# A change to a kernel

A Trainium2 kernel in Tile for eight cores. Each change is traced through the code before it is run; then its result is given, and at the end why.

## The inputs

From the reference program:

~~~python
D_MODEL = 1024
BATCH = 1
SEQ = 256
DEPTH = 2
N_MIXERS = 2
N_SUB = 3
EPS = 1e-6
HG_KDIM = 128
HG_HEADS = D_MODEL // HG_KDIM
HG_VDIM = D_MODEL // HG_HEADS
HG_F = HG_HEADS * HG_KDIM
HG_CHUNK = 64
GM_FFN = 6 * D_MODEL
GM_HALF = GM_FFN // 2
GM_GROUPS = 8
GM_GDIM = GM_HALF // GM_GROUPS
GM_CHUNK = 128
D_FF = ((8 * D_MODEL // 3 + 127) // 128) * 128
N_HGRN = (DEPTH + 1) // 2
N_GMLP = DEPTH // 2
kernel_name = "hybrid_hgrn2_gmlp_macaron_adaln"
_drawn_inputs = setup_float32
def setup_float32(seed: int = 0) -> dict:
    key = jax.random.key(0)
    ks = jax.random.split(key, 24)
    f32 = jnp.float32
    def nrm(k, shape, s):
        return s * jax.random.normal(k, shape, f32)
    return {
        "x": nrm(ks[0], (BATCH, SEQ, D_MODEL), 1.0),
        "c": nrm(ks[1], (BATCH, D_MODEL), 1.0),
        "ada_w": nrm(ks[2], (DEPTH, D_MODEL, 3 * N_SUB * D_MODEL), 0.5 * D_MODEL ** -0.5),
        "ada_b": nrm(ks[3], (DEPTH, 3 * N_SUB * D_MODEL), 0.02),
        "norm_pre": 1.0 + nrm(ks[4], (DEPTH, N_SUB, D_MODEL), 0.02),
        "norm_post": 1.0 + nrm(ks[5], (DEPTH, N_SUB, D_MODEL), 0.02),
        "ffn_w_in": nrm(ks[6], (DEPTH, 2, D_MODEL, 2 * D_FF), D_MODEL ** -0.5),
        "ffn_w_out": nrm(ks[7], (DEPTH, 2, D_FF, D_MODEL), D_FF ** -0.5),
        "hg_w_in": nrm(ks[8], (N_HGRN, D_MODEL, 2 * HG_F + 2 * D_MODEL), D_MODEL ** -0.5),
        "hg_w_out": nrm(ks[9], (N_HGRN, D_MODEL, D_MODEL), D_MODEL ** -0.5),
        "hg_out_norm": 1.0 + nrm(ks[10], (N_HGRN, HG_VDIM), 0.02),
        "hg_lb": nrm(ks[11], (DEPTH + 1, HG_F), 0.1),
        "gm_w_in": nrm(ks[12], (N_GMLP, D_MODEL, GM_FFN), D_MODEL ** -0.5),
        "gm_b_in": nrm(ks[13], (N_GMLP, GM_FFN), 0.02),
        "gm_ln_g": 1.0 + nrm(ks[14], (N_GMLP, GM_HALF), 0.02),
        "gm_ln_b": nrm(ks[15], (N_GMLP, GM_HALF), 0.02),
        "gm_w_s": nrm(ks[16], (N_GMLP, GM_GROUPS, GM_CHUNK, GM_CHUNK), GM_CHUNK ** -0.5),
        "gm_b_s": 1.0 + nrm(ks[17], (N_GMLP, GM_GROUPS, GM_CHUNK), 0.02),
        "gm_w_out": nrm(ks[18], (N_GMLP, GM_HALF, D_MODEL), GM_HALF ** -0.5),
    }
def setup_float32(seed=0):
    import zlib
    import numpy as np
    out = dict(_drawn_inputs(seed))
    spreads = {}
    factors = {'norm_pre': 4.254,
     'norm_post': 5.616,
     'hg_out_norm': 7.929,
     'hg_lb': 8.0,
     'gm_b_in': 8.0,
     'gm_ln_g': 8.0,
     'gm_ln_b': 8.0,
     'gm_b_s': 8.0}
    for name, (base, spread) in spreads.items():
        noise = np.random.default_rng([zlib.crc32(name.encode()), seed]).standard_normal(out[name].shape)
        drawn = base * np.exp(spread * noise) if base else spread * noise
        out[name] = __import__('jax').numpy.asarray(drawn.astype(out[name].dtype))
    for name, factor in factors.items():
        out[name] = (out[name] * factor).astype(out[name].dtype)
    return out
def setup_inputs():
    return {k: jnp.asarray(v).astype(jnp.bfloat16) for k, v in setup_float32(0).items()}
~~~

## The kernel

This version passes the check below.

~~~python
import ml_dtypes
import numpy as np
import concourse.bass as bass
from concourse import mybir
BF = mybir.dt.bfloat16
F32 = mybir.dt.float32
I32 = mybir.dt.int32
ACTF = mybir.ActivationFunctionType
OP = mybir.AluOpType
AX = mybir.AxisListType
ALL = ("core_a", "core_b", "hbm")
EPS = 1e-6
RSQRT_MAGIC = float(0x5F3759DF)
NCH = 8
FF = 352
KT = (128, 128, 96)
GC = 384
BIG = 2.0 ** 62
WINDOW = 3
FREE = 14
def input_shard_spec():
    return {
        "c": (None, ALL),
        "ada_w": (None, ALL, None),
        "ffn_w_out": (None, None, ALL, None),
        "hg_w_out": (None, ALL, None),
        "hg_lb": (None, ALL),
        "gm_ln_g": (None, ALL),
        "gm_ln_b": (None, ALL),
        "gm_w_s": (None, ALL, None, None),
        "gm_b_s": (None, ALL, None),
        "gm_w_out": (None, ALL, None),
    }
def _tables():
    n = 128
    t = np.arange(n)[None, :]
    s = np.arange(n)[:, None]
    G = np.zeros((n, 9, n), np.float32)
    M = np.zeros((n, 8, n), np.float32)
    for l in range(7):
        L = 2 << l
        same = (t // L) == (s // L)
        mid = (t // L) * L + L // 2
        right = t >= mid
        G[:, l] = np.where(right, (s >= mid) & (s <= t), (s > t) & (s < mid)) & same
        M[:, l] = same & right & (s < mid)
    G[:, 7] = s > t
    G[:, 8] = s <= t
    M[:, 7] = s == t
    ident = np.eye(n, dtype=np.float32)
    tri = (s <= t).astype(np.float32)
    stat = (t // 8 == s // 8) / 1024.0
    tab = np.concatenate([ident, tri, stat, G.reshape(n, -1), M.reshape(n, -1)], axis=1)
    return tab.astype(ml_dtypes.bfloat16)
def kernel(tc, ins, outs):
    nc = tc.nc
    x, out = ins["x"], outs[0]
    pid = nc.sync.partition_id()
    tab_d = nc.inline_tensor(_tables(), name="tables")
    E = mybir.EngineType
    pe, act, dve, pool, sp = nc.tensor, nc.scalar, nc.vector, nc.gpsimd, nc.sync
    with (
        tc.sbuf_pool(name="cst", bufs=1) as cp,
        tc.sbuf_pool(name="wts", bufs=1) as wp,
        tc.sbuf_pool(name="xch", bufs=1) as xp,
        tc.sbuf_pool(name="wk", bufs=2) as wk,
        tc.psum_pool(name="ps", bufs=1) as pp,
    ):
        a2a = [[xp.tile([128, 8, 128], BF, name=f"a2a{s}{h}") for h in range(2)] for s in range(6)]
        agb = [[xp.tile([128, 8, NCH, 16], BF, name=f"ag{s}{h}") for h in range(2)] for s in range(6)]
        modb = [xp.tile([128, 8, 24], F32, name=f"mod{i}") for i in range(6)]
        ag0 = [xp.tile([128, 8, NCH, 16], BF, name=f"agx{h}") for h in range(2)]
        lnst = [xp.tile([128, 8, 3], F32, name=f"lnst{h}") for h in range(2)]
        shared = [t[:] for p in a2a for t in p] + [t[:] for p in agb for t in p]
        shared += [t[:] for t in modb + ag0 + lnst]
        with (
            tc.collective(replica_groups=[list(range(8))], shared_outs=shared, sems=34) as cc,
            tc.manual_schedule(engines={E.PE, E.Activation, E.DVE, E.Pool, E.SP}),
        ):
            sems = list(cc.sems)
            last = [None]
            def mm(*a, **k):
                last[0] = pe.matmul(*a, **k)
            def tr(*a, **k):
                last[0] = pe.transpose(*a, **k)
            def send(dst, src, **pat):
                sem = sems.pop()
                inc = cc.remote_dma_broadcast_einops(dst, src, remote_sem=sem, **pat)
                cc.wait_inc(sem, inc, acquire=[dst])
            flow = []
            queue = []
            def bulk(dst, src):
                if lazy[0]:
                    queue.append((dst, src))
                    return
                d = sp.dma_start(out=dst, in_=src)
                if len(flow) >= WINDOW and len(flow) > FREE:
                    tc.add_manual_dep(d.ins, flow[-WINDOW].ins.name, mybir.DependencyInfo(
                        mybir.DependencyClass.Sync, mybir.DependencyReason.DATA), reason="load window")
                flow.append(d)
            lazy = [False]
            def pump(n):
                for dst, src in queue[:n]:
                    d = sp.dma_start(out=dst, in_=src)
                    tc.add_manual_dep(d.ins, last[0].ins.name, mybir.DependencyInfo(
                        mybir.DependencyClass.Sync, mybir.DependencyReason.DATA), reason="load pace")
                del queue[:n]
            ada = {}
            def load_ada(i, eng=None):
                ada[i] = wp.tile([128, 3072], BF, name=f"ada{i}", tag="ada", bufs=3)
                src = ins["ada_w"][i // 3, :, (i % 3) * 3072:(i % 3 + 1) * 3072]
                if eng is not None:
                    eng.dma_start(out=ada[i][:], in_=src)
                else:
                    for k in range(4):
                        bulk(ada[i][:, k * 768:(k + 1) * 768], src[:, k * 768:(k + 1) * 768])
            load_ada(0, act)
            c_sb = cp.tile([128, 1], BF, name="c_sb")
            sp.dma_start(out=c_sb[:], in_=ins["c"][0].rearrange("(p o) -> p o", o=1))
            tab = cp.tile([128, 384 + 17 * 128], BF, name="tab")
            sp.dma_start(out=tab[:, 0:384], in_=tab_d[:, 0:384])
            xo = cp.tile([128, 2, 128], BF, name="xo")
            for h in range(2):
                sp.dma_start(out=xo[:, h, :], in_=x[0, bass.ds(pid * 16 + h * 128, 16), :].rearrange("t (c d) -> (t c) d", d=128))
            prm = cp.tile([96, 128], BF, name="prm")
            sp.dma_start(out=prm[0:48, :], in_=ins["norm_pre"].rearrange("l s (c d) -> (l s c) d", d=128))
            sp.dma_start(out=prm[48:96, :], in_=ins["norm_post"].rearrange("l s (c d) -> (l s c) d", d=128))
            adab = [cp.tile([72, 128], BF, name=f"adab{l}") for l in range(2)]
            sp.dma_start(out=adab[0][:], in_=ins["ada_b"][0].rearrange("(c d) -> c d", d=128))
            lbn = cp.tile([128, 3, 128], BF, name="lbn")
            sp.dma_start(out=lbn[:], in_=ins["hg_lb"].rearrange("(o a) b -> o a b", o=1).broadcast_to([128, 3, 128]))
            w_in = {}
            w_out = {}
            def load_ffn(i):
                l, j = i // 2, i % 2
                wi = wp.tile([128, NCH, 2, FF], BF, name=f"wi{i}", tag="wi", bufs=2)
                for q in range(4 if i == 0 else 0):
                    a, k = q // 2, q % 2 * 4
                    bulk(wi[:, k:k + 4, a, :], ins["ffn_w_in"][l, j, k * 128:(k + 4) * 128, a * 8 * FF:(a + 1) * 8 * FF]
                         .rearrange("(k p) e -> p k e", p=128)[:, :, bass.ds(pid * FF, FF)])
                for k in range(NCH if i > 0 else 0):
                    bulk(wi[:, k], ins["ffn_w_in"][l, j, k * 128:(k + 1) * 128, :]
                         .rearrange("p (a e) -> p a e", a=2)[:, :, bass.ds(pid * FF, FF)])
                w_in[i] = wi
                wo = wp.tile([128, 3, 1024], BF, name=f"wo{i}", tag="wo", bufs=2)
                for k in range(3):
                    for q in range(2):
                        bulk(wo[0:KT[k], k, q * 512:(q + 1) * 512], ins["ffn_w_out"][l, j, k * 128:k * 128 + KT[k], q * 512:(q + 1) * 512])
                w_out[i] = wo
            load_ffn(0)
            sp.dma_start(out=adab[1][:], in_=ins["ada_b"][1].rearrange("(c d) -> c d", d=128))
            onm = cp.tile([128, 1], BF, name="onm")
            sp.dma_start(out=onm[:], in_=ins["hg_out_norm"][0].rearrange("(p o) -> p o", o=1))
            load_ada(1)
            hwi = wp.tile([128, NCH, 4, 128], BF, name="hwi")
            for k in range(NCH):
                bulk(hwi[:, k], ins["hg_w_in"][0, k * 128:(k + 1) * 128, :]
                     .rearrange("p (f e) -> p f e", f=4)[:, :, bass.ds(pid * 128, 128)])
            for q in range(2):
                n = 17 * 64
                bulk(tab[:, 384 + q * n:384 + (q + 1) * n], tab_d[:, 384 + q * n:384 + (q + 1) * n])
            hwo = wp.tile([128, 1024], BF, name="hwo")
            bulk(hwo[:], ins["hg_w_out"][0])
            gbu = cp.tile([3, 128], BF, name="gbu")
            sp.dma_start(out=gbu[:], in_=ins["gm_b_in"][0, bass.ds(pid * GC, GC)].rearrange("(a b) -> a b", b=128))
            gbv = cp.tile([1, GC], BF, name="gbv")
            sp.dma_start(out=gbv[:], in_=ins["gm_b_in"][:, bass.ds(pid * GC + 8 * GC, GC)])
            glg = cp.tile([128, GC], BF, name="glg")
            sp.dma_start(out=glg[:], in_=ins["gm_ln_g"].broadcast_to([128, GC]))
            glb = cp.tile([1, GC], BF, name="glb")
            sp.dma_start(out=glb[:], in_=ins["gm_ln_b"][:, :])
            gws = cp.tile([128, 128], BF, name="gws")
            sp.dma_start(out=gws[:], in_=ins["gm_w_s"][0, 0])
            gbs = cp.tile([1, 128], BF, name="gbs")
            sp.dma_start(out=gbs[:], in_=ins["gm_b_s"][0])
            lazy[0] = True
            load_ada(2)
            load_ffn(1)
            load_ada(3)
            load_ffn(2)
            load_ada(4)
            gwi = wp.tile([128, NCH, 2, GC], BF, name="gwi")
            for k in range(NCH):
                bulk(gwi[:, k], ins["gm_w_in"][0, k * 128:(k + 1) * 128, :]
                     .rearrange("p (a e) -> p a e", a=2)[:, :, bass.ds(pid * GC, GC)])
            gwo = wp.tile([128, 3, 1024], BF, name="gwo")
            for k in range(3):
                for q in range(2):
                    bulk(gwo[:, k, q * 512:(q + 1) * 512], ins["gm_w_out"][0, k * 128:(k + 1) * 128, q * 512:(q + 1) * 512])
            load_ada(5)
            load_ffn(3)
            ident = tab[:, 0:128]
            tri = tab[:, 128:256]
            Gt = tab[:, 384:384 + 9 * 128]
            Mt = tab[:, 384 + 9 * 128:384 + 17 * 128].rearrange("p (l t) -> p l t", t=128)
            onesV = cp.tile([128, 128], BF, name="onesV")
            dve.memset(onesV[:], 1.0 / 128)
            ones1 = cp.tile([128, 128], BF, name="ones1")
            dve.memset(ones1[:], 1.0)
            epsc = cp.tile([128, 1], F32, name="epsc")
            dve.memset(epsc[:], EPS)
            nhalf = cp.tile([128, 1], F32, name="nhalf")
            dve.memset(nhalf[:], -0.5)
            def act_tables(name):
                act.preload_act_table_set(name)
            SILU, LN_EXP, GELU = "silu_and_others", "natural_log_exp_and_others", "gelu_apprx_tanh_and_others"
            identf = cp.tile([128, 128], F32, name="identf")
            statf = cp.tile([128, 128], F32, name="statf")
            act_tables(LN_EXP)
            ce = cp.tile([128, 1], F32, name="ce")
            act.activation(ce[:], c_sb[:], ACTF.Exp, scale=-1.0)
            dve.tensor_scalar(ce[:], ce[:], 1.0, None, OP.add)
            dve.reciprocal(ce[:], ce[:])
            cond = cp.tile([128, 1], BF, name="cond")
            dve.tensor_tensor(cond[:], ce[:], c_sb[:], OP.mult)
            dve.tensor_copy(statf[:], tab[:, 256:384])
            dve.tensor_copy(identf[:], ident)
            def warm(dst, n):
                for _ in range(n):
                    mm(dst, ident, ident, start=True, stop=True)
            def idle(q, n):
                warm(pp.tile([128, 128], F32, name="ps_w", tag=f"y{q}")[:], n)
            def ada_mm(i):
                ps = pp.tile([128, 24], F32, name="ps_ada", tag="st")
                for j in range(24):
                    mm(ps[:, j:j + 1], ada[i][:, j * 128:(j + 1) * 128], cond[:], start=True, stop=True)
                sb = wk.tile([128, 24], F32, name="ada_sb")
                act.copy(sb[:], ps[:])
                send(modb[i][:], sb[:], repeat="R p f -> S p R f")
            def rows_to_cols(src, rows, name, tag="st"):
                ps = pp.tile([128, rows], BF, name="ps_rt", tag=tag)
                tr(ps[:], src, tab[0:rows, 0:rows])
                sb = cp.tile([128, rows], F32, name=name)
                dve.tensor_copy(sb[:], ps[:])
                return sb
            coefs = {}
            def mods_dve(i):
                eng = dve if i == 0 else pool
                red = wk.tile([128, 24], F32, name="mods_r")
                dve.tensor_reduce(red[:], modb[i][:].rearrange("p r j -> p j r"), AX.X, OP.add)
                m = cp.tile([128, 24], F32, name=f"mods{i}")
                eng.tensor_tensor(m[:], red[:], adabT[i // 3][:, (i % 3) * 24:(i % 3 + 1) * 24], OP.add)
                ac = wk.tile([128, 2, NCH], F32, name="ac")
                eng.tensor_scalar(m[:, 8:16], m[:, 8:16], 1.0, None, OP.add)
                eng.tensor_tensor(ac[:, 0, :], m[:, 8:16], prmT[:, i * 8:i * 8 + 8], OP.mult)
                eng.tensor_tensor(ac[:, 1, :], m[:, 16:24], prmT[:, 48 + i * 8:56 + i * 8], OP.mult)
                coefs[i] = [ac, m[:, 0:8]]
            def mods_bc(i):
                ac = coefs[i][0]
                acb = wk.tile([128, 2, 16, NCH], F32, name="acb", tag="acb", bufs=1)
                pool.tensor_copy(acb[:], ac[:].unsqueeze(2).broadcast_to([128, 2, 16, NCH]))
                coefs[i].append(acb)
            def mods_pe(i):
                acb = coefs[i][2]
                ps = pp.tile([128, 2, 128], F32, name="ps_ac", tag="st")
                for j in range(2):
                    mm(ps[:, j, :], acb[:, j].rearrange("p t c -> p (t c)"), identf[:], start=True, stop=True)
                tb = wk.tile([128, 2, 128], F32, name="act")
                act.copy(tb[:], ps[:])
                coefs[i] = (tb[:, 0, :], coefs[i][1], tb[:, 1, :])
            def bc_ch(ap):
                return ap.unsqueeze(2).broadcast_to([128, NCH, 16])
            def row_sq(src, ss):
                jk = wk.tile([128, 128], BF, name="c_sq")
                act.activation(jk[:], src, ACTF.Square, accum_out=ss)
            def tok_mean(ss, n, name):
                ps = pp.tile([128, n], F32, name="ps_st", tag="st")
                mm(ps[:], statf[:], ss, start=True, stop=True)
                return ps
            def rsqrt(v, name):
                y = wk.tile([128, 1], F32, name=name)
                pool.tensor_tensor(y[:], v, nhalf[:], OP.pow)
                return y
            h_now = {}
            def publish(s, h, hb):
                buf = agb[s][h] if s >= 0 else ag0[h]
                send(buf[:], hb, repeat="R p c t -> S p R c t")
                h_now[h] = lambda ch: buf[:, :, ch, :]
            def contig(s, h, hc):
                dve.tensor_copy(hc[:].rearrange("p c (r t) -> p r c t", t=16), agb[s][h][:])
            adabT = [None, None]
            xres = [cp.tile([128, 128], F32, name=f"xres{h}") for h in range(2)]
            ss0 = [wk.tile([128, 1], F32, name="c_s0") for h in range(2)]
            for h in range(2):
                row_sq(xo[:, h, :], ss0[h][:])
            ada_mm(0)
            vsq = [[cp.tile([128, 1], F32, name=f"vsq{h}{q}") for q in range(2)] for h in range(2)]
            r0 = []
            for h in range(2):
                ps = pp.tile([128, 1], F32, name="ps_r0", tag=f"o{h}")
                mm(ps[:], statf[:], ss0[h][:], start=True, stop=True)
                dve.tensor_scalar(vsq[h][0][:], ps[:], EPS, None, OP.add)
                r0.append(rsqrt(vsq[h][0][:], "r0"))
            prmT = rows_to_cols(prm[:], 96, "prmT")
            adabT[0] = rows_to_cols(adab[0][:], 72, "adabT0")
            half = prmT[:, 48:96].rearrange("p (l s c) -> p l s c", l=2, s=3)
            for j in (0, 2):
                dve.tensor_scalar(half[:, :, j, :], half[:, :, j, :], 0.5, None, OP.mult)
            xr, pt0 = [], []
            for h in range(2):
                xr.append(wk.tile([128, 128], BF, name="c_hs"))
                act.activation(xr[h][:], xo[:, h, :], ACTF.Copy, scale=r0[h][:])
                pt0.append(pp.tile([128, 128], F32, name="ps_pt", tag=f"y{h}"))
                mm(pt0[h][:], xr[h][:], ident, start=True, stop=True)
            hg_keep = {}
            mods_dve(0)
            for h in range(2):
                pt = pt0[h][:].rearrange("p (t c) -> p c t", t=16)
                ha = wk.tile([128, NCH, 16], F32, name="c_xa")
                dve.tensor_tensor(ha[:], pt, bc_ch(coefs[0][0][:, 0, :]), OP.mult)
                hb = wk.tile([128, NCH, 16], BF, name="c_hb")
                dve.tensor_tensor(hb[:], ha[:], bc_ch(coefs[0][1]), OP.add)
                publish(-1, h, hb[:])
            lb_max = cp.tile([128, 128], F32, name="lb_mx")
            dve.tensor_tensor(lb_max[:], lbn[:, 0, :], lbn[:, 1, :], OP.max)
            dve.tensor_tensor(lb_max[:], lb_max[:], lbn[:, 2, :], OP.max)
            lb_e = cp.tile([128, 3, 128], F32, name="lb_e")
            dve.tensor_tensor(lb_e[:], lbn[:], lb_max[:].unsqueeze(1).broadcast_to([128, 3, 128]), OP.subtract)
            act.activation(lb_e[:], lb_e[:], ACTF.Exp)
            hg_keep["e"] = lb_e
            act_tables(SILU)
            mods_bc(0)
            for h in range(2):
                dve.tensor_copy(xres[h][:], xo[:, h, :])
            evac = [None]
            def emit_out(s, h, lhs, rhs, parts):
                po = [pp.tile([128, 4, 128], F32, name="ps_o", tag=f"o{b}") for b in range(2)]
                src = wk.tile([128, 8, 16, NCH], BF, name="a2a_src")
                n = len(parts)
                def unit(kt):
                    for b in range(2):
                        for d in range(4):
                            mm(po[b][:, d, :], lhs(kt, b * 4 + d), rhs(kt), start=(kt == 0 and d == 0), stop=(kt == n - 1 and d == 3), skip_group_check=True)
                        if kt < n - 1:
                            continue
                        o_v = po[b][:].rearrange("p c (s t) -> p s t c", t=16)
                        s_v = src[:, :, :, b * 4:b * 4 + 4]
                        if b == 0:
                            dve.tensor_copy(s_v, o_v)
                        else:
                            evac[0] = act.copy(s_v, o_v)
                    if kt == n - 1:
                        send(a2a[s][h][:], src[:].rearrange("p s t c -> p s (t c)"), rearrange="R p S f -> S p R f")
                return [lambda kt=kt: unit(kt) for kt in range(n)]
            def ffn_units(i, s, h):
                hv = h_now[h]
                hid = [wk.tile([128, 128], BF, name=f"hid{j}") for j in range(3)]
                pab = [None] * 3
                def w_unit(j, ab):
                    n = KT[j]
                    if ab == 0:
                        pab[j] = pp.tile([128, 2, 128], F32, name="ps_ab", tag=f"ab{j}")
                    p = pab[j]
                    if j == 0 and ab == 0:
                        warm(p[:, 0, :], 26 if s == 0 and h == 0 else 4)
                    for k in range(NCH):
                        mm(p[0:n, ab, :], w_in[i][:, k, ab, j * 128:j * 128 + n], hv(k), start=(k == 0), stop=(k == NCH - 1))
                def post(j):
                    n, p = KT[j], pab[j]
                    e = wk.tile([128, 128], F32, name="f_e")
                    act.activation(e[0:n, :], p[0:n, 0, :], ACTF.Silu)
                    dve.tensor_tensor(hid[j][0:n, :], e[0:n, :], p[0:n, 1, :], OP.mult)
                o = emit_out(s, h, lambda kt, ch: w_out[i][0:KT[kt], kt, ch * 128:(ch + 1) * 128],
                             lambda kt: hid[kt][0:KT[kt], :], KT)
                u = {f"{'ab'[ab]}{j}": (lambda j=j, ab=ab: w_unit(j, ab)) for j in range(3) for ab in range(2)}
                u.update({f"p{j}": (lambda j=j: post(j)) for j in range(3)})
                u.update({f"w{j}": o[j] for j in range(3)})
                return u
            def hg_setup_b():
                e = hg_keep["e"]
                sm = cp.tile([128, 128], F32, name="lb_s")
                dve.tensor_tensor(sm[:], e[:, 0, :], e[:, 1, :], OP.add)
                dve.tensor_tensor(sm[:], sm[:], e[:, 2, :], OP.add)
                dve.reciprocal(sm[:], sm[:])
                lb = cp.tile([128, 128], F32, name="lb_n")
                dve.tensor_tensor(lb[:], e[:, 0, :], sm[:], OP.mult)
                oml = cp.tile([128, 128], F32, name="oml_n")
                dve.tensor_scalar(oml[:], lb[:], -1.0, 1.0, OP.mult, OP.add)
                lbh = cp.tile([128, 128], BF, name="lb_h")
                dve.tensor_copy(lbh[:], oml[:])
                lbl = cp.tile([128, 128], BF, name="lb_l")
                dve.tensor_tensor(lbl[:], oml[:], lbh[:], OP.subtract)
                hg_keep["hl"] = (lb, lbh, lbl)
            def hg_setup_c():
                lb, lbh, lbl = hg_keep["hl"]
                ps = pp.tile([128, 128], F32, name="ps_lb", tag="st")
                mm(ps[:, 0:1], lbh[:], ident[:, 0:1], start=True, stop=False)
                mm(ps[:, 0:1], lbl[:], ident[:, 0:1], start=False, stop=True)
                omt = cp.tile([128, 1], F32, name="omt")
                dve.tensor_copy(omt[:], ps[:, 0:1])
                onf = cp.tile([128, 1], F32, name="onf")
                dve.tensor_copy(onf[:], onm[:])
                hg_keep["c"] = (lb, omt, onf)
                adabT[1] = rows_to_cols(adab[1][:], 72, "adabT1")
            def hg_units(s, h):
                lb, omt, onf = hg_keep["c"]
                t = {}
                hv = h_now[h]
                def u_hc():
                    t["hc"] = wk.tile([128, NCH, 128], BF, name="h_contig")
                    contig(s - 1, h, t["hc"])
                def u_nat():
                    pfi = pp.tile([128, 2, 128], F32, name="ps_fi", tag="ab0")
                    for k in range(NCH):
                        mm(pfi[:], t["hc"][:, k, :], hwi[:, k, 1:3, :], start=(k == 0), stop=(k == NCH - 1))
                    e = wk.tile([128, 128], F32, name="hg_e", tag="b6")
                    act.activation(e[:], pfi[:, 0, :], ACTF.Exp, scale=-1.0)
                    dve.tensor_scalar(e[:], e[:], BIG, None, OP.min)
                    r = wk.tile([128, 128], F32, name="hg_r", tag="b7")
                    dve.tensor_tensor(r[:], e[:], lb[:], OP.mult)
                    ln1 = wk.tile([128, 128], F32, name="hg_ln1", tag="f_e")
                    act.activation(ln1[:], e[:], ACTF.Ln, bias=1.0)
                    act.activation(r[:], r[:], ACTF.Ln, bias=1.0)
                    t.update(r=r, ln1=ln1, pfi=pfi)
                def u_nat2():
                    r, ln1, pfi = t["r"], t["ln1"], t["pfi"]
                    ln = wk.tile([128, 128], F32, name="hg_ln")
                    dve.tensor_tensor(ln[:], r[:], ln1[:], OP.subtract)
                    hi = wk.tile([128, 128], BF, name="hg_hi")
                    dve.tensor_copy(hi[:], ln[:])
                    lo = wk.tile([128, 128], BF, name="hg_lo")
                    dve.tensor_tensor(lo[:], ln[:], hi[:], OP.subtract)
                    t.update(hi=hi, lo=lo)
                def u_v():
                    v = cp.tile([128, 128], BF, name=f"hg_v{h}")
                    act.copy(v[:], t["pfi"][:, 1, :])
                    t["v"] = v
                def u_tr(j):
                    if j == 0:
                        t["pq"] = pp.tile([128, 3, 128], F32, name="ps_qfg", tag="ab1")
                        t["e3"] = wk.tile([128, 3, 128], F32, name="hg_e3", tag="b3")
                        warm(t["pq"][:, 0, :], 8 if h == 0 else 0)
                    pq, e = t["pq"], t["e3"]
                    col = (0, 1, 3)[j]
                    for k in range(NCH):
                        mm(pq[:, j, :], hwi[:, k, col, :], hv(k), start=(k == 0), stop=(k == NCH - 1))
                    act.activation(e[:, j, :], pq[:, j, :], ACTF.Exp, scale=1.0 if j == 1 else -1.0)
                def u_r3(a, b):
                    e = t["e3"][:, a:b, :]
                    dve.tensor_scalar(e, e, BIG, None, OP.min)
                    if a == 0:
                        t["r3"] = wk.tile([128, 3, 128], F32, name="hg_r3", tag="b5")
                    r = t["r3"][:, a:b, :]
                    act.activation(r, e, ACTF.Ln, bias=1.0)
                    act.activation(r, r, ACTF.Exp, scale=-1.0)
                def u_arg():
                    pa = [pp.tile([128, 4, 128], F32, name="ps_arg", tag=f"o{b}") for b in range(2)]
                    for b in range(2):
                        for q, w in enumerate((t["hi"], t["lo"])):
                            if b == 0:
                                mm(pa[0][:], w[:], Gt[:, 0:512], start=(q == 0), stop=(q == 1))
                            else:
                                mm(pa[1][:, 0:3, :], w[:], Gt[:, 512:896], start=(q == 0), stop=False, skip_group_check=True)
                                mm(pa[1][:, 3, :], w[:], Gt[:, (7 + h) * 128:(8 + h) * 128], start=False, stop=(q == 1), skip_group_check=True)
                    t["pa"] = pa
                def u_E(b):
                    if b == 0:
                        t["E"] = wk.tile([128, 8, 128], BF, name="hg_E", tag="b0")
                    act.activation(t["E"][:, b * 4:b * 4 + 4, :], t["pa"][b][:], ACTF.Exp)
                def u_qkg():
                    r, pq = t["r3"], t["pq"]
                    kq = wk.tile([128, 2, 128], BF, name="hg_kq")
                    dve.tensor_scalar(kq[:, 0, :], r[:, 1, :], omt[:, 0:1], None, OP.mult)
                    dve.tensor_tensor(kq[:, 1, :], r[:, 0, :], pq[:, 0, :], OP.mult)
                    t.update(kq=kq, kT=kq[:, 0, :], qT=kq[:, 1, :])
                def u_g():
                    r, pq = t["r3"], t["pq"]
                    gT = wk.tile([128, 128], F32, name="hg_gT")
                    dve.scalar_tensor_tensor(gT[:], pq[:, 2, :], onf[:], r[:, 2, :], OP.mult, OP.mult)
                    t["gT"] = gT
                def u_x(b):
                    Ex = t["E"]
                    if b == 0:
                        t["x"] = wk.tile([128, 2, 8, 128], BF, name="hg_x", tag="b1")
                        t["kx"], t["qx"] = t["x"][:, 0], t["x"][:, 1]
                        if h == 0:
                            hg_keep["kx"], hg_keep["v"] = t["kx"], t["v"]
                    sl = slice(b * 4, b * 4 + 4)
                    dve.tensor_tensor(t["x"][:, :, sl, :], Ex[:, sl, :].unsqueeze(1).broadcast_to([128, 2, 4, 128]),
                                      t["kq"][:].unsqueeze(2).broadcast_to([128, 2, 4, 128]), OP.mult)
                def u_sc(b):
                    if b == 0:
                        t["P"] = wk.tile([128, 8, 128], BF, name="hg_P", tag="b2")
                    P, kx, qx = t["P"], t["kx"], t["qx"]
                    psc = pp.tile([128, 4, 128], F32, name="ps_sc", tag=f"o{b}")
                    for j in range(4):
                        l = b * 4 + j
                        if l < 7:
                            mm(psc[:, j, :], kx[:, l, :], qx[:, l, :], start=True, stop=True)
                        else:
                            mm(psc[:, j, :], t["kT"], t["qT"], start=True, stop=True)
                    dve.tensor_tensor(P[:, b * 4:b * 4 + 4, :], psc[:], Mt[:, b * 4:b * 4 + 4, :], OP.mult)
                    if b == 1 and h == 1:
                        pcx = pp.tile([128, 128], F32, name="ps_cx", tag="ab2")
                        mm(pcx[:], hg_keep["kx"][:, 7, :], qx[:, 7, :], start=True, stop=True)
                        Px = wk.tile([128, 128], BF, name="hg_Px")
                        act.copy(Px[:], pcx[:])
                        t["Px"] = Px
                def u_ho():
                    P = t["P"]
                    po = pp.tile([128, 128], F32, name="ps_ho", tag="ab2")
                    if h == 1:
                        mm(po[:], hg_keep["v"][:], t["Px"][:], start=True, stop=False)
                    for l in range(8):
                        mm(po[:], t["v"][:], P[:, l, :], start=(l == 0 and h == 0), stop=(l == 7))
                    osq = wk.tile([128, 128], BF, name="hg_osq")
                    act.activation(osq[:], po[:], ACTF.Square)
                    og = wk.tile([128, 128], F32, name="hg_og", tag="b7")
                    dve.tensor_tensor(og[:], t["gT"][:], po[:], OP.mult)
                    t.update(osq=osq, og=og)
                def u_hn():
                    osq, og = t["osq"], t["og"]
                    pst = pp.tile([128, 128], F32, name="ps_hst", tag="ab2")
                    mm(pst[:], onesV[:], osq[:], start=True, stop=True)
                    lr = wk.tile([128, 128], F32, name="hg_lr", tag="b6")
                    act.activation(lr[:], pst[:], ACTF.Ln, bias=epsc[:])
                    act.activation(lr[:], lr[:], ACTF.Exp, scale=-0.5)
                    oh = wk.tile([128, 128], BF, name="hg_oh")
                    dve.tensor_tensor(oh[:], og[:], lr[:], OP.mult)
                    t["oh"] = oh
                u = dict(hc=u_hc, nat=u_nat, nat2=u_nat2, v=u_v, r3=lambda: u_r3(0, 3), E0=lambda: u_E(0), E1=lambda: u_E(1), x0=lambda: u_x(0), x1=lambda: u_x(1), gt=u_g, q=lambda: u_tr(0), g=lambda: u_tr(2), f=lambda: u_tr(1), arg=u_arg, qkg=u_qkg,
                         sc0=lambda: u_sc(0), sc1=lambda: u_sc(1), ho=u_ho, hn=u_hn)
                (u["out"],) = emit_out(
                    s, h, lambda kt, ch: hwo[:, ch * 128:(ch + 1) * 128], lambda kt: t["oh"][:], (128,))
                return u
            gm = {}
            def gm_setup(i):
                if i == 0:
                    gm["bu"] = rows_to_cols(gbu[:], 3, "gm_bu", "y0")
                    ps = pp.tile([128, 128], BF, name="ps_wsT", tag="st")
                    tr(ps[:], gws[:], ident)
                    wsT = cp.tile([128, 128], BF, name="wsT")
                    dve.tensor_tensor(wsT[:], tri, ps[:], OP.mult)
                    gm["wsT"] = wsT
                    return
                ps2 = pp.tile([1, 128], F32, name="ps_wsum", tag="y1")
                mm(ps2[:], ones1[:, 0:1], gm["wsT"][:], start=True, stop=True)
                wsr = cp.tile([1, 128], F32, name="wsr")
                dve.tensor_copy(wsr[:], ps2[:])
                wsh = cp.tile([1, 128], BF, name="wsh")
                dve.tensor_copy(wsh[:], wsr[:])
                wsl = cp.tile([1, 128], BF, name="wsl")
                dve.tensor_tensor(wsl[:], wsr[:], wsh[:], OP.subtract)
                gm["rows"] = (wsh, wsl)
            def gm_units(s, h):
                t = {}
                hv = h_now[h]
                def u_hc():
                    t["hc"] = wk.tile([128, NCH, 128], BF, name="h_contig")
                    contig(s - 1, h, t["hc"])
                def u_v():
                    pv = pp.tile([128, GC], F32, name="ps_v", tag="ab0")
                    for k in range(NCH):
                        mm(pv[:], t["hc"][:, k, :], gwi[:, k, 1, :], start=(k == 0), stop=False)
                    mm(pv[:], ones1[0:1, :], gbv[:], start=False, stop=True)
                    t["pv"] = pv
                def u_vg():
                    pv = t["pv"]
                    vg = wk.tile([128, GC], BF, name="gm_vg", tag="b0")
                    act.activation(vg[:], pv[:], ACTF.Gelu_apprx_tanh)
                    st = wk.tile([128, 6], F32, name="gm_bn")
                    dve.bn_stats(st[:], vg[:])
                    mv = wk.tile([128, 2], F32, name="gm_mv")
                    dve.bn_aggr(mv[:], st[:])
                    tp = wk.tile([128, 3], F32, name="gm_tp")
                    dve.memset(tp[:, 0:1], float(GC))
                    dve.tensor_copy(tp[:, 1:2], mv[:, 0:1])
                    dve.tensor_scalar(tp[:, 2:3], mv[:, 1:2], float(GC), None, OP.mult)
                    send(lnst[h][:], tp[:], repeat="R p f -> S p R f")
                    t["vg"] = vg
                def u_u(j):
                    if j == 0:
                        t["pu"] = pp.tile([128, 3, 128], F32, name="ps_u", tag="ab1")
                        t["uT"] = wk.tile([128, 3, 128], BF, name="gm_uT", tag="b3")
                        if h == 0:
                            warm(t["pu"][:, 0, :], 8)
                    pu, uT = t["pu"], t["uT"]
                    for k in range(NCH):
                        mm(pu[:, j, :], gwi[:, k, 0, j * 128:(j + 1) * 128], hv(k), start=(k == 0), stop=(k == NCH - 1))
                def u_ug():
                    for j in range(3):
                        act.activation(t["uT"][:, j, :], t["pu"][:, j, :], ACTF.Gelu_apprx_tanh, bias=gm["bu"][:, j:j + 1])
                def u_b():
                    wsh, wsl = gm["rows"]
                    t["psp"] = pp.tile([128, 3, 128], F32, name="ps_sp", tag="ab2")
                    for j in range(3):
                        gl = glb[:, j * 128:(j + 1) * 128]
                        mm(t["psp"][:, j, :], gl, wsh[:], start=(j == 0), stop=False, skip_group_check=True)
                        mm(t["psp"][:, j, :], gl, wsl[:], start=False, stop=False, skip_group_check=True)
                        mm(t["psp"][:, j, :], ones1[0:1, :], gbs[:], start=False, stop=False, skip_group_check=True)
                def u_ln():
                    mv = wk.tile([128, 2], F32, name="gm_mv2")
                    dve.bn_aggr(mv[:], lnst[h][:].rearrange("p r f -> p (r f)"))
                    dve.tensor_scalar(mv[:, 1:2], mv[:, 1:2], EPS, None, OP.add)
                    rs = rsqrt(mv[:, 1:2], "gmr")[:]
                    t.update(mv=mv, rs=rs)
                def u_vh():
                    mv = t["mv"]
                    vh = wk.tile([128, GC], BF, name="gm_vh", tag="b5")
                    dve.scalar_tensor_tensor(vh[:], t["vg"][:], mv[:, 0:1], glg[:], OP.subtract, OP.mult)
                    t["vh"] = vh
                def u_wr():
                    wr = wk.tile([128, 128], BF, name="gm_wr")
                    dve.tensor_scalar(wr[:], gm["wsT"][:], t["rs"], None, OP.mult)
                    t["wr"] = wr
                def u_sp():
                    hid = wk.tile([128, 3, 128], BF, name="gm_hid", tag="b6")
                    for j in range(3):
                        mm(t["psp"][:, j, :], t["vh"][:, j * 128:(j + 1) * 128], t["wr"][:], start=False, stop=True, skip_group_check=True)
                    for j in range(3):
                        dve.tensor_tensor(hid[:, j, :], t["uT"][:, j, :], t["psp"][:, j, :], OP.mult)
                    t["hid"] = hid
                u = dict(hc=u_hc, v=u_v, vg=u_vg, ug=u_ug, u0=lambda: u_u(0), u1=lambda: u_u(1), u2=lambda: u_u(2), b=u_b, ln=u_ln, vh=u_vh, wr=u_wr, sp=u_sp)
                o = emit_out(s, h, lambda kt, ch: gwo[:, kt, ch * 128:(ch + 1) * 128], lambda kt: t["hid"][:, kt, :], (128,) * 3)
                u.update(o0=o[0], o1=o[1], o2=o[2])
                return u
            xb = [cp.tile([128, 128], BF, name=f"xb{h}") for h in range(2)]
            def chain_segs(s, h):
                t = {}
                C = coefs[s][2]
                v_old, v_new = vsq[h][s % 2], vsq[h][(s + 1) % 2]
                def c_y():
                    py = pp.tile([128, 128], F32, name="ps_y", tag=f"y{h}")
                    for r in range(8):
                        mm(py[:], a2a[s][h][:, r, :], ident, start=(r == 0), stop=(r == 7))
                    ss = wk.tile([128, 3], F32, name="c_ss")
                    row_sq(py[:], ss[:, 0:1])
                    t.update(ss=ss, py=py)
                def c_d():
                    ss, py = t["ss"], t["py"]
                    yc = wk.tile([128, 128], F32, name="c_yc")
                    dve.tensor_tensor(yc[:], C, py[:], OP.mult)
                    if s < 5:
                        jk = wk.tile([128, 128], F32, name="c_jk")
                        dve.tensor_tensor_reduce(jk[:], xres[h][:], yc[:], 2.0, 0.0, OP.mult, OP.add, ss[:, 1:2])
                        row_sq(yc[:], ss[:, 2:3])
                    t["yc"] = yc
                def c_s():
                    ss = t["ss"]
                    ps = tok_mean(ss[:, 0:1], 1, "rp")
                    v = wk.tile([128, 1], F32, name="rpv")
                    dve.tensor_scalar(v[:], ps[:], EPS, None, OP.add)
                    t["r"] = rsqrt(v[:], "rp")
                    if s < 5:
                        q = wk.tile([128, 1], F32, name="c_q")
                        dve.reciprocal(q[:], v[:])
                        t["q"] = q
                def c_m():
                    r = t["r"][:]
                    if s == 5:
                        xb = wk.tile([128, 128], BF, name="c_xb")
                        dve.scalar_tensor_tensor(xb[:], t["yc"][:], r, xres[h][:], OP.mult, OP.add)
                        send(agb[s][h][:].rearrange("p r c t -> p r (c t)"), xb[:], repeat="R p f -> S p R f")
                        return
                    ps = tok_mean(t["ss"][:, 1:3], 2, "rq")
                    m = wk.tile([128, 2], F32, name="c_m")
                    dve.tensor_copy(m[:], ps[:])
                    w = wk.tile([128, 1], F32, name="c_w")
                    dve.scalar_tensor_tensor(w[:], m[:, 1:2], t["q"][:], v_old[:], OP.mult, OP.add)
                    dve.scalar_tensor_tensor(v_new[:], m[:, 0:1], r, w[:], OP.mult, OP.add)
                    t["rq"] = rsqrt(v_new[:], "rq")
                def c_x():
                    dve.scalar_tensor_tensor(xres[h][:], t["yc"][:], t["r"][:], xres[h][:], OP.mult, OP.add)
                    xa = wk.tile([128, 128], F32, name="c_xa")
                    dve.tensor_tensor(xa[:], xres[h][:], coefs[s + 1][0], OP.mult)
                    t["xa"] = xa
                def c_h():
                    hs = wk.tile([128, 128], BF, name="c_hs")
                    dve.tensor_scalar(hs[:], t["xa"][:], t["rq"][:], None, OP.mult)
                    t["hs"] = hs
                def c_t():
                    pt = pp.tile([128, 128], F32, name="ps_pt", tag=f"y{h}")
                    mm(pt[:], t["hs"][:], ident, start=True, stop=True)
                    hb = wk.tile([128, NCH, 16], BF, name="c_hb")
                    dve.tensor_tensor(hb[:], pt[:].rearrange("p (t c) -> p c t", t=16), bc_ch(coefs[s + 1][1]), OP.add)
                    publish(s, h, hb[:])
                return dict(Y=c_y, D=c_d, S=c_s, M=c_m, W=c_x, H=c_h, T=c_t)
            def final(h):
                src = agb[5][h][:].rearrange("p r c t -> p r (c t)")
                dst = out[0, h * 128:(h + 1) * 128, :].rearrange("(r t) (c d) -> (t c) r d", t=16, d=128)
                d = sp.dma_start(out=dst, in_=src)
                if h == 0:
                    tc.add_manual_dep(d.ins, evac[0].ins.name, mybir.DependencyInfo(
                        mybir.DependencyClass.Sync, mybir.DependencyReason.DATA), reason="queue order")
            def run(order, *dicts, **fns):
                table = {}
                for d in dicts:
                    table.update(d)
                table.update(fns)
                for n in order.split():
                    if n.isdigit():
                        pump(int(n))
                    elif n[0] == "K":
                        idle(int(n[1]), int(n[2:]))
                    elif n in table:
                        table[n]()
            def pre(p, d):
                return {p + k: v for k, v in d.items()}
            def mods_fns(i):
                return dict(AD=lambda: ada_mm(i), MD=lambda: mods_dve(i), MB=lambda: mods_bc(i), MP=lambda: mods_pe(i))
            def ffn(i, s, c, orders, first=None, **fns):
                for h in range(2):
                    run(orders[h], first if first is not None and h == 0 else ffn_units(i, s, h), c, fns)
                    c = chain_segs(s, h)
                return c
            PLAIN = ("a0 4 b0 p0 Y 2 a1 D S b1 M W MD p1 a2 b2 H p2 w0 T MB {0} w1 w2",
                     "MP a0 4 b0 p0 Y 2 a1 D S b1 M W p1 a2 b2 H p2 w0 T {1} w1 w2 AD")
            def plain(g0="", g1=""):
                return [o.format(g0, g1) for o in PLAIN]
            c = ffn(0, 0, {}, ("a0 a1 a2 LB b0 p0 b1 p1 LC b2 p2 w0 w1 w2 MP0",
                               "a0 b0 p0 AD Y a1 D S b1 MD MB M p1 a2 b2 MP W H p2 w0 T w1 w2"),
                    MP0=lambda: mods_pe(0), LB=hg_setup_b, LC=hg_setup_c, **mods_fns(1))
            act_tables(LN_EXP)
            u = hg_units(1, 0)
            run("q hc nat 4 Y g f 4 nat2 S D r3 arg 2 M qkg W E0 E1 v x0 H 4 x1 T sc0 sc1 AD gt", u, c, mods_fns(2))
            w = hg_units(1, 1)
            run("1ho 2q 4 2hc 1hn 2nat 4 2g 1out 2f 2nat2 MD MB 2arg 4 2r3 2E0 2E1", pre("1", u), pre("2", w), mods_fns(2))
            c = chain_segs(1, 0)
            run("MP Y 4 S 2v 2qkg 2x0 D 2x1 M 2sc0 4 W H 2sc1 T 2gt 4 2ho", pre("2", w), c, mods_fns(2))
            f = ffn_units(1, 2, 0)
            run("a0 2hn b0 2out AD", pre("2", w), f, mods_fns(3))
            act_tables(SILU)
            c = chain_segs(1, 1)
            def both(i):
                f, g = mods_fns(i + 1), mods_fns(i + 2)
                return dict(f, AD=g["AD"])
            o = plain("G0", "G1")
            c = ffn(1, 2, c, (o[0].replace("a0 4 b0", "4"), o[1]), first=f, G0=lambda: gm_setup(0), G1=lambda: gm_setup(1), **both(2))
            c = ffn(2, 3, c, plain(), **both(3))
            act_tables(GELU)
            u = gm_units(4, 0)
            run("u0 4 hc v vg Y u1 S D 4 u2 ug ln M W b K016 vh H wr T MD MB", u, c, mods_fns(5))
            w = gm_units(4, 1)
            run("1sp 1o0 1o1 1o2 2u0 2hc MP 2v 4 2vg 2u1", pre("1", u), pre("2", w), mods_fns(5))
            c = chain_segs(4, 0)
            run("Y D S 2u2 2ug 2ln M 2b K126 2vh 2wr W H T 2sp 2o0 2o1 2o2", pre("2", w), c, mods_fns(5))
            act_tables(SILU)
            c = chain_segs(4, 1)
            pump(99)
            c = ffn(3, 5, c, ("a0 b0 p0 Y a1 D S b1 M W p1 a2 b2 H p2 w0 T w1 w2", "a0 b0 p0 Y a1 D S b1 p1 M a2 b2 p2 w0 w1 w2"))
            final(0)
            run("Y D S M", c)
            final(1)
~~~

## The check

Each version is built for the chip and then run in the instruction-level simulator with its race detector on. The run must end, and the outputs must be finite and agree with the reference within bounds. A version can fail by a data race, a semaphore race, a deadlock, NaN or inf, wrong values, a read of memory that it has not written, or a refusal by the build. The simulator fills memory that was never written with NaN and refuses most reads of bytes that still belong to an earlier tile. Tile gives a tile its slot at its first write; tiles of one tag take their slots in the order in which the code first writes them, while other ready work may be reordered; a deadlock over slots is found when the kernel is built. The race detector takes semaphore waits and drains, with what follows from them, as order. Queue order serves between TensorE's matmuls and transposes, except in the row-tile case below; on another engine it does not order a compute instruction's write after an earlier compute instruction's read, whatever the distance. It also counts as data races, when nothing orders them, two engines on one PSUM bank and 32-partition quadrant, reads included; two matmuls from different row tiles of one tiling mode into one bank and quadrant; and two Pool instructions in which different Q7 cores both read or both write the same 16 partitions, the cores being counted from each operand's start partition. A wait on an engine's compute instruction covers its earlier compute instructions. Most reads of SBUF or PSUM bytes last written under another tensor's name are refused, padding included.

## Change 1, to the kernel above

~~~diff
--- before.py
+++ after.py
@@ -17,7 +17,7 @@
 GC = 384
 BIG = 2.0 ** 62
 WINDOW = 3
-FREE = 14
+FREE = 4
 def input_shard_spec():
     return {
         "c": (None, ALL),
@@ -391,7 +391,7 @@
                 onf = cp.tile([128, 1], F32, name="onf")
                 dve.tensor_copy(onf[:], onm[:])
                 hg_keep["c"] = (lb, omt, onf)
-                adabT[1] = rows_to_cols(adab[1][:], 72, "adabT1")
+                adabT[1] = rows_to_cols(adab[1][:], 72, "adabT1", "y1")
             def hg_units(s, h):
                 lb, omt, onf = hg_keep["c"]
                 t = {}
@@ -653,11 +653,9 @@
                         send(agb[s][h][:].rearrange("p r c t -> p r (c t)"), xb[:], repeat="R p f -> S p R f")
                         return
                     ps = tok_mean(t["ss"][:, 1:3], 2, "rq")
-                    m = wk.tile([128, 2], F32, name="c_m")
-                    dve.tensor_copy(m[:], ps[:])
                     w = wk.tile([128, 1], F32, name="c_w")
-                    dve.scalar_tensor_tensor(w[:], m[:, 1:2], t["q"][:], v_old[:], OP.mult, OP.add)
-                    dve.scalar_tensor_tensor(v_new[:], m[:, 0:1], r, w[:], OP.mult, OP.add)
+                    dve.scalar_tensor_tensor(w[:], ps[:, 1:2], t["q"][:], v_old[:], OP.mult, OP.add)
+                    dve.scalar_tensor_tensor(v_new[:], ps[:, 0:1], r, w[:], OP.mult, OP.add)
                     t["rq"] = rsqrt(v_new[:], "rq")
                 def c_x():
                     dve.scalar_tensor_tensor(xres[h][:], t["yc"][:], t["r"][:], xres[h][:], OP.mult, OP.add)
@@ -703,20 +701,20 @@
                     run(orders[h], first if first is not None and h == 0 else ffn_units(i, s, h), c, fns)
                     c = chain_segs(s, h)
                 return c
-            PLAIN = ("a0 4 b0 p0 Y 2 a1 D S b1 M W MD p1 a2 b2 H p2 w0 T MB {0} w1 w2",
-                     "MP a0 4 b0 p0 Y 2 a1 D S b1 M W p1 a2 b2 H p2 w0 T {1} w1 w2 AD")
+            PLAIN = ("a0 4 b0 p0 Y 2 a1 D S b1 M W H a2 b2 p1 p2 MD w0 T MB {0} w1 w2",
+                     "MP a0 4 b0 p0 Y 2 a1 D S b1 M W H a2 b2 p1 p2 w0 T {1} w1 w2 AD")
             def plain(g0="", g1=""):
                 return [o.format(g0, g1) for o in PLAIN]
-            c = ffn(0, 0, {}, ("a0 a1 a2 LB b0 p0 b1 p1 LC b2 p2 w0 w1 w2 MP0",
-                               "a0 b0 p0 AD Y a1 D S b1 MD MB M p1 a2 b2 MP W H p2 w0 T w1 w2"),
+            c = ffn(0, 0, {}, ("a0 a1 a2 LB b0 p0 b1 p1 b2 p2 LC w0 w1 w2 AD MP0",
+                               "a0 b0 p0 Y a1 MD MB D S b1 MP M W H a2 b2 p1 p2 w0 T w1 w2"),
                     MP0=lambda: mods_pe(0), LB=hg_setup_b, LC=hg_setup_c, **mods_fns(1))
             act_tables(LN_EXP)
             u = hg_units(1, 0)
-            run("q hc nat 4 Y g f 4 nat2 S D r3 arg 2 M qkg W E0 E1 v x0 H 4 x1 T sc0 sc1 AD gt", u, c, mods_fns(2))
+            run("q hc nat 5 Y g f 5 nat2 S D r3 arg M K024 qkg E0 E1 v x0 W H x1 T sc0 sc1 AD gt", u, c, mods_fns(2))
             w = hg_units(1, 1)
-            run("1ho 2q 4 2hc 1hn 2nat 4 2g 1out 2f 2nat2 MD MB 2arg 4 2r3 2E0 2E1", pre("1", u), pre("2", w), mods_fns(2))
+            run("5 1ho 2q 2hc 1hn 2nat 2g 1out 2f 2nat2 MD MB 2arg K112 4 2r3 2E0 2E1 2qkg 2x0", pre("1", u), pre("2", w), mods_fns(2))
             c = chain_segs(1, 0)
-            run("MP Y 4 S 2v 2qkg 2x0 D 2x1 M 2sc0 4 W H 2sc1 T 2gt 4 2ho", pre("2", w), c, mods_fns(2))
+            run("MP Y 5 2v 2x1 D S 2sc0 M 2sc1 W H K112 T 2gt 2ho 4", pre("2", w), c, mods_fns(2))
             f = ffn_units(1, 2, 0)
             run("a0 2hn b0 2out AD", pre("2", w), f, mods_fns(3))
             act_tables(SILU)
@@ -725,7 +723,7 @@
                 f, g = mods_fns(i + 1), mods_fns(i + 2)
                 return dict(f, AD=g["AD"])
             o = plain("G0", "G1")
-            c = ffn(1, 2, c, (o[0].replace("a0 4 b0", "4"), o[1]), first=f, G0=lambda: gm_setup(0), G1=lambda: gm_setup(1), **both(2))
+            c = ffn(1, 2, c, (o[0].replace("a0 4 b0", "7"), o[1]), first=f, G0=lambda: gm_setup(0), G1=lambda: gm_setup(1), **both(2))
             c = ffn(2, 3, c, plain(), **both(3))
             act_tables(GELU)
             u = gm_units(4, 0)
@@ -737,7 +735,7 @@
             act_tables(SILU)
             c = chain_segs(4, 1)
             pump(99)
-            c = ffn(3, 5, c, ("a0 b0 p0 Y a1 D S b1 M W p1 a2 b2 H p2 w0 T w1 w2", "a0 b0 p0 Y a1 D S b1 p1 M a2 b2 p2 w0 w1 w2"))
+            c = ffn(3, 5, c, ("a0 b0 p0 Y a1 D S b1 M W H a2 b2 p1 p2 w0 T w1 w2", "a0 b0 p0 Y a1 D S b1 p1 M a2 b2 p2 w0 w1 w2"))
             final(0)
             run("Y D S M", c)
             final(1)
~~~

### Trace

Step 1. The diff, hunk by hunk.
- `FREE = 4`: the load-window dependency in `bulk` starts at an earlier load. SP queue only.
- `adabT1` goes to PSUM tag `y1` instead of `st`.
- `c_m`: the copy `m` is dropped; two `scalar_tensor_tensor` calls read PSUM `ps` directly.
- `PLAIN` and the ffn(0) orders: `p1` moves after `a2 b2`, `H` earlier, `AD`, `MD`, `MB`, `MP`, `LC` moved.
- HGRN runs: pump counts change, `K024` and `K112` (tags `y0`, `y1`) are added, and `2qkg 2x0` move into the second run.
- ffn(1): `"a0 4 b0"` becomes `"7"` instead of `"4"`.
- Last ffn(3): reordered only.

Step 2. `FREE`. The condition is `len(flow) >= WINDOW and len(flow) > FREE`. The first load with a dependency is now at len 5, waiting on `flow[2]`, an earlier SP load. Every target is earlier on the same queue, and loads in `flow` fill fresh slots (ada0, ada1, wi0, wo0, hwi, tab, hwo). No wait points forward, so this closes.

Step 3. Tag `y1` for `adabT1`. The PSUM tags are `st, y0, y1, o0, o1, ab0, ab1, ab2`: eight, one bank each. In the first ffn order `LC` stands after `p2`. The earlier `y1` tile is `pt0[1]`, read by the `ha` op before any unit. The following one is `ps_y` of chain(0,1), in the HGRN run. The transpose is read at once by `dve.tensor_copy(sb[:], ps[:])`. The use is disjoint in time.

Step 4. `c_m`. Are the new operands legal on VectorE? `scalar_tensor_tensor(w[:], ps[:, 1:2], t["q"][:], v_old[:], ...)` has one PSUM tensor input; `q` and `v_old` are SBUF. The second has `ps[:, 0:1]`, scalar `r` and `w`, again one. The Trainium skill's PSUM page allows at most one PSUM tensor input for a VectorE instruction, so both hold. The columns are written by `mm(ps[:], statf[:], ss, ...)` with `ss[:, 1:3]`, two columns. `r` is in `t["r"]` from `c_s`, and every order keeps `S` before `M`.

Step 5. ffn(0) orders. `AD` (ada 1) is now at the end of order 0, before `MP0`; ada1 was loaded eagerly. In order 1, `MD MB` precede `MP`, and `MP` precedes `W`, which reads `coefs[1][0]`. `acb` has one slot: acb0 is read by `MP0` in order 0, before `MB` of order 1 writes acb1. `chain_segs(0, 0)` is made after `MP0`, so `coefs[0][2]` is the `act` copy. PE waits at `MP` for Pool, Pool for DVE, DVE for `modb[1]`; the sends come from order 0. There is no cycle.

Step 6. HGRN run order. In run 1, `v` precedes `x0`, which stores `t["v"]`. `kq` comes from `qkg` before `x0`. `K024` takes `y0` while chain(0,1) uses `y1`. In run 2, `2qkg 2x0` follow `2r3 2E0`; for h=1 `u_x` does not read `t["v"]`. `2v` precedes `2ho`. `K112` in runs 2 and 3 takes `y1` while chain(1,0) uses `y0`. Nothing is read ahead of its assignment.

Step 7. Pump counts. Lazy loads are only issued, and only traced, by `pump(n)`: `for dst, src in queue[:n]`. Does each weight have its DMA in the program before its first reader? The queue, by index:
- ada2 0–3 (four slices of 768 columns)
- ffn1 4–17 (8 + 6)
- ada3 18–21
- ffn2 22–35
- ada4 36–39
- gwi 40–47
- gwo 48–53
- ada5 54–57
- ffn3 58–71

New cumulative counts:
- Run 1: `5`, `5` → 10. `AD` (ada 2) needs 4; met.
- Run 2: `5`, `4` → 19.
- Run 3: `5`, `4` → 28.
- Run 4: `a0`, `b0` of ffn1 need 18, `AD` (ada 3) needs 22; met.
- ffn(1) order 0: `7` and `2` → 37. Order 1: `4` and `2` → 43; its last `AD` is `both(2)`, `g = mods_fns(4)`, needing 40; met.
- ffn(2) needs 36 for wi2 and wo2; met. Order 0: `4`, `2` → 49. Order 1: `4`, `2` → 55.
- Last token of ffn(2) order 1: `AD` from `both(3)`, with `g = mods_fns(i + 2)`, so `ada_mm(5)`. It needs 58.

The count is 55, so indices 0 to 54 are issued: only the first 768 columns of ada5.

Step 8. Check that against the passing version. Old pumps: run 1 `4 4 2 4` = 14, run 2 `4 4 4` → 26, run 3 `4 4 4` → 38, ffn(1) `4 2` → 44 and `4 2` → 50, ffn(2) → 56 and 62. At `ada_mm(5)` it was 62, above 58. The disagreement belongs to the change: the new runs pump 10 + 9 + 9 + 9, against 14 + 12 + 12 + 6, seven fewer.

Step 9. What does `ada_mm(5)` do? `mm(ps[:, j:j + 1], ada[i][:, j * 128:(j + 1) * 128], cond[:], ...)` for j = 0 to 23. j = 0 to 5 read columns 0 to 767, written by index 54. j = 6 reads columns 768 to 895, whose load is index 55, issued only by the `4` after `u0` in the GELU run. So no write of those bytes precedes the read in the code, and no dependency can be drawn; the later DMA would only be ordered after the read. Tag `ada` has three slots, so ada5 takes the slot of ada2. Columns 768 to 3071 there still hold ada2's bytes, last written under another tile's name. The check refuses such a read. This does not depend on the schedule.

Step 10. Could a slot deadlock come first? Index 54 waits for ada2's last reader, `AD` in run 1, long past. wi2 and wo2 (22–35) want the ffn0 slots, last read in ffn(0). wi3 and wo3 (58 on) come after the GELU `4`s and `pump(99)`, wanting ffn1's slots, already read. gwi and gwo (through 53) are issued by 55 and before their readers. No cycle appears.

Step 11. The remaining reorderings. In `PLAIN`, `p1 p2` after `b2` still follow `a1 b1 a2 b2` and precede `w1 w2`; `H` follows `M W`; `MD` reads `modb` sent by an earlier `AD`. The last ffn(3) order keeps the same relations. These close.

Step 12. Weighing. The one fault is the load of ada5, three slices short when `ada_mm(5)` reads them. It is certain on every schedule and stands in the printed code. The forecast is a refused read of another tile's bytes, at j = 6 of `ada_mm(5)`.

Verdict before the run: it reads memory that it has not written, or goes out of bounds (chance of passing: 3 in 100).

### Result

The version read memory that it had not written, or went out of bounds.

~~~text
concourse.bass_interp.WorkerFailure: Worker process crashed during simulation: 1 (exit code 1), 2 (exit code 1), 3 (exit code 1), 4 (exit code 1), 5 (exit code 1), 6 (exit code 1), 7 (exit code 1), 8 (exit code 1)
Worker 1 raised RuntimeError: Attempt to read data for sbuf tensor ada5_221 (id: 69) accessed memory that's potentially conflicting with
- ada2_212 (line 110, id: 60)
(The other workers' errors are in this exception's `raised`, and on stderr.)
~~~

## Trying a fix

Steps 7 to 9 found this: `ada5_221` (id 69) is ada5 read by `ada_mm(5)` after 55 of the 58 loads needed; `ada2_212` (line 110, id 60) is the slot's earlier tile. Three more loads must be pumped before that `AD`, best inside ffn(2).

~~~diff
--- before.py
+++ after.py
@@ -725,5 +725,5 @@
             o = plain("G0", "G1")
             c = ffn(1, 2, c, (o[0].replace("a0 4 b0", "7"), o[1]), first=f, G0=lambda: gm_setup(0), G1=lambda: gm_setup(1), **both(2))
-            c = ffn(2, 3, c, plain(), **both(3))
+            c = ffn(2, 3, c, plain("3"), **both(3))
             act_tables(GELU)
             u = gm_units(4, 0)
~~~

The `3` falls into the `{0}` place of ffn(2) order 0, so the counts become 52 there and 58 after order 1: all four ada5 slices are traced before `ada_mm(5)`. Their slot's last reader, `ada_mm(2)`, is long traced, and wi3 still starts only in the GELU run. Earlier counts stay. The reordered chain, the new idles and the PSUM reads of `c_m` showed no fault when recounted; a hidden race there is the remaining risk. Chance of passing: 88 in 100.

The patched version passed the check.

The pass confirms that 58 loads before `ada_mm(5)` suffice; the patched version was not run on a chip. The patch cures the fault: the three slices now have their loads traced ahead of the read. It gives up a little of the change's lighter pumping, as three loads are paced behind `T` of ffn(2) order 0. A pump nearer that `AD`, in the `{1}` place, would also reach 58. No run tested a single hunk of change 1 alone.

## Why change 1 failed

After `lazy[0] = True` a load exists in the program only once `pump(n)` issues it, so every slice must be pumped before the code of its reader. The 62 loads of the kernel as first printed protected this one. The rule comes from the check: most reads of SBUF or PSUM bytes last written under another tensor's name are refused. A chip would be harmed too: by the code, stale weights would enter the modulation. Not run.

The trace in hindsight. Steps 7 and 9 decided it, and both runs bear out the count and the slot.

Four details are false, and none bears on the outcome. Step 2 says "loads in `flow` fill fresh slots (ada0, ada1, ...": `load_ada(0, act)` uses `eng.dma_start`, so `ada0` never enters `flow`. Step 7 says "`a0`, `b0` of ffn1 need 18": they read only `w_in`, indices 4 to 11, so 12 loads suffice; 18 is the need of the later `w` units. Step 6 says "`K112` in runs 2 and 3 takes `y1` while chain(1,0) uses `y0`": `chain_segs(1, 0)` is made only after run 2, so this holds for run 3 alone. Step 10 says that `wi3` and `wo3` "come after the GELU `4`s and `pump(99)`": with 55 loads issued, the three `4`s of the GELU runs issue indices 55 to 66, so these loads begin in the first of them, and `pump(99)` issues the remaining 67 to 71.

The patched version's pass settles, for the simulator only, the points of steps 3 to 6 and 11 about `adabT1`, the direct PSUM reads in `c_m` and the reordering.

To carry over. When pump counts in a paced load queue are changed, sum the loads issued before each reader, for every weight up to the end. With indices counted from 0, the sum must exceed the highest queue index of the slices that this reader reads.
